# A change to a kernel

A Trainium2 kernel in Tile. Each change is traced through the code before it is run; then its result is given, and at the end why.

## The inputs

From the reference program:

~~~python
D_MODEL = 2048
BATCH = 1
SEQ = 256
DEPTH = 2
MIX_WIDTH = 2048
CONV_WIDTH = 1024
CONV_KERNEL = 31
MOBA_HEADS = 8
MOBA_HEAD_DIM = 128
MOBA_WIDTH = MOBA_HEADS * MOBA_HEAD_DIM
MOBA_BLOCK = 256
MOBA_TOPK = 3
MOBA_QCHUNK = 32
EVEN_IN = 3 * CONV_WIDTH + 4 * MOBA_WIDTH
DSA_HEADS = 16
DSA_HEAD_DIM = 128
DSA_WIDTH = DSA_HEADS * DSA_HEAD_DIM
Q_LORA = 512
KV_LORA = 256
IDX_HEADS = 16
IDX_DIM = 64
DSA_TOPK_MAX = 256
DSA_QCHUNK = 128
ODD_IN = Q_LORA + KV_LORA + IDX_DIM + IDX_HEADS + DSA_WIDTH
N_EVEN = (DEPTH + 1) // 2
N_ODD = DEPTH // 2
EPS = 1e-6
DEPTH_2 = 1
N_DN_HEADS = 8
DN_HEAD_DIM = 128
DN_WIDTH = N_DN_HEADS * DN_HEAD_DIM
N_FOURIER_GROUPS = 8
FOURIER_GROUP_DIM = 128
FOURIER_WIDTH = N_FOURIER_GROUPS * FOURIER_GROUP_DIM
CONV_WIDTH_2 = 5
CHUNK = 64
D_FF = 4 * D_MODEL
N_BRANCHES = 2
SPLIT_SIZES = (DN_WIDTH, DN_WIDTH, DN_WIDTH, DN_WIDTH, FOURIER_WIDTH, 4 * N_DN_HEADS, N_BRANCHES * D_MODEL)
IN_WIDTH = int(sum(SPLIT_SIZES))
def setup_inputs(seed=0):
    out = dict(first_inputs(seed))
    for name, value in second_inputs(seed + 1).items():
        if name != "x":
            out[name + "_2"] = value
    return out
def setup_inputs(seed=0):
    import zlib
    import numpy as np
    out = dict(_drawn_inputs(seed))
    spreads = {}
    factors = {'even_norm': 7.755,
     'even_b_glu': 8.0,
     'even_b_dw': 6.25,
     'even_conv_ln_g': 8.0,
     'even_conv_ln_b': 8.0,
     'even_b_pw': 7.255,
     'odd_norm': 4.294,
     'odd_q_norm': 5.846,
     'odd_kv_norm': 8.0,
     'odd_ik_ln_g': 5.805,
     'odd_ik_ln_b': 6.809,
     'g_mix_2': 4.341,
     'g_dn_head_2': 22.498,
     'g_mlp_2': 12.021,
     'g_final_2': 8.425}
    for name, (base, spread) in spreads.items():
        noise = np.random.default_rng([zlib.crc32(name.encode()), seed]).standard_normal(out[name].shape)
        drawn = base * np.exp(spread * noise) if base else spread * noise
        out[name] = jnp.asarray(drawn.astype(out[name].dtype))
    for name, factor in factors.items():
        out[name] = (out[name] * factor).astype(out[name].dtype)
    return out
~~~

## The kernel

This version passes the check below. Parts that the changes do not touch are left out, as marked.

~~~python
import math
from functools import partial
from contextlib import ExitStack
import numpy as np
import concourse.bass as bass
import concourse.tile as tile
from concourse import mybir
from concourse._compat import with_exitstack
F32 = mybir.dt.float32
F32R = mybir.dt.float32r
BF16 = mybir.dt.bfloat16
AF = mybir.ActivationFunctionType
ALU = mybir.AluOpType
AX = mybir.AxisListType
PSUM = bass.MemoryType.PSUM
P = 128
T = 256
D = 2048
EPS = 1e-6
EPS2 = 128 * EPS * EPS
NEG = -1e30
GONE = -3e38
RK, RB = 2, 5
WK, WB = 2, 3
PACE = 1.4
DB = 7
PACE2 = 0.57
Y1, Y2 = 8, 8
ORD = ((0, 1, 2, 3), (4, 5, 6, 7, 8, 9))
COLS = [
    ("even_norm", 16), ("b_glu", 16), ("b_dw", 8), ("ln_g", 8), ("ln_b", 8), ("b_pw", 8),
    ("odd_norm", 16), ("q_norm", 4), ("kv_norm", 2), ("ik_g", 1), ("ik_b", 1),
    ("final_norm", 16), ("g_mix", 16), ("g_mlp", 16), ("g_head", 1), ("w_dw", 248), ("conv_w", 120),
]
COL_AT = {}
_n = 0
for _k, _w in COLS:
    COL_AT[_k] = (_n, _w)
    _n += _w
NCOLS = _n
@with_exitstack
def body(ctx: ExitStack, tc: tile.TileContext, I, out, stop=None, dbg=None):
    nc = tc.nc
    cst = ctx.enter_context(tc.tile_pool(name="cst", bufs=1))
    wp = ctx.enter_context(tc.tile_pool(name="wp", bufs=3))
    act = ctx.enter_context(tc.tile_pool(name="act", bufs=4))
    tmp = ctx.enter_context(tc.tile_pool(name="tmp", bufs=2))
    pan = ctx.enter_context(tc.tile_pool(name="pan", bufs=2, space=PSUM))
    pms = ctx.enter_context(tc.tile_pool(name="pms", bufs=4, space=PSUM))
    g0 = cst.tile([P, 16], F32, name="g0")
    with tc.high_priority():
        nc.sync.dma_start(g0, I["cols"][:, 0:16])
    cols = cst.tile([P, NCOLS], F32, name="cols")
    nc.gpsimd.dma_start(cols, I["cols"])
    kons = cst.tile([P, 128 + 384], F32, name="kons")
    nc.gpsimd.dma_start(kons, I["kons"])
    ident = kons[:, 0:128]
    cmask = kons[:, 128:512]
    ones = cst.tile([P, P], F32, name="ones")
    nc.vector.memset(ones, 1.0)
    eps = cst.tile([P, 1], F32, name="eps")
    nc.vector.memset(eps, EPS)
    eps2 = cst.tile([P, 1], F32, name="eps2")
    nc.vector.memset(eps2, EPS2)
    def col(name, j, n=1):
        o, _ = COL_AT[name]
        return cols[:, o + j : o + j + n]
    blk = ExitStack()
    b1 = blk.enter_context(tc.tile_pool(name="b1", bufs=1))
    xres = b1.tile([P, 2, D], F32, name="xres")
    def ms(name, tag="ms"):
        return pms.tile([P, 512], F32, name=name, tag=tag, bufs=2)
    def mb(name):
        return ms(name, "mb")
    def ps_panel(name):
        return pan.tile([P, 2, 512], F32, name=name, tag="pan")
    aside, due = [], [0.0]
    def split_w(raw, nk, ncol, name):
        with tc.high_priority():
            hi = wp.tile([P, WK, 512], F32R, name=f"wh_{name}", tag="wh", bufs=WB)
            lo = wp.tile([P, WK, 512], F32R, name=f"wl_{name}", tag="wl", bufs=WB)
            h, l = hi[:, :nk, :ncol], lo[:, :nk, :ncol]
            nc.scalar.copy(h, raw)
            sub = nc.vector.tensor_sub(l, raw, h.bitcast(F32))
        if aside:
            with tc.issue_after(sub.ins):
                due[0] += PACE * nk
                while aside and due[0] >= 1:
                    due[0] -= 1
                    aside.pop(0)()
        if behind:
            with tc.issue_after(sub.ins):
                run_behind(PACE2 * nk)
        return h, l
    behind, paid = [], [0.0]
    def run_behind(us=None):
        paid[0] += us or 0
        while behind and (us is None or paid[0] > 0):
            try:
                paid[0] -= next(behind[0])
            except StopIteration:
                behind.pop(0)
        if not behind:
            paid[0] = 0.0
    def finish_aside():
        while aside:
            aside.pop(0)()
    uid = [0]
    here = [b1]
    def gemm(W, c0, ncol, kts, xs, mode, ps, before=None):
        n = len(kts)
        at = 0
        rk = 2 if before else RK
        for s in range(0, n, rk):
            grp = kts[s : s + rk]
            uid[0] += 1
            if before and s % 4 == 0:
                before(s // 4)
            with tc.high_priority():
                raw = wp.tile([P, RK, 512], F32, name=f"wr_{uid[0]}", tag="wr", bufs=RB)
                nc.sync.dma_start(
                    raw[:, : len(grp), :ncol],
                    W[grp[0] * P : (grp[-1] + 1) * P, c0 : c0 + ncol].rearrange(
                        "(k p) c -> p k c", p=P
                    ),
                )
            for u in range(0, len(grp), WK):
                sub = grp[u : u + WK]
                wh, wl = split_w(raw[:, u : u + len(sub), :ncol], len(sub), ncol, f"{uid[0]}_{u}")
                for k, kt in enumerate(sub):
                    xh, xl = xs(kt)
                    first, last = at == 0, at == n - 1
                    at += 1
                    if mode == "A":
                        for tt in range(2):
                            o = ps[:, tt, :ncol]
                            t0, t1 = tt * P, (tt + 1) * P
                            nc.tensor.matmul(o, xh[:, t0:t1], wh[:, k, :], start=first, stop=False)
                            nc.tensor.matmul(o, xh[:, t0:t1], wl[:, k, :], start=False, stop=False)
                            nc.tensor.matmul(o, xl[:, t0:t1], wh[:, k, :], start=False, stop=last)
                    else:
                        for j in range((ncol + P - 1) // P):
                            m = min(P, ncol - j * P)
                            o = ps[:m, j // 2, (j % 2) * T : (j % 2 + 1) * T]
                            c = slice(j * P, j * P + m)
                            st = first and j % 2 == 0
                            nc.tensor.matmul(o, wh[:, k, c], xh, start=st, stop=False, skip_group_check=True)
                            nc.tensor.matmul(o, wh[:, k, c], xl, start=False, stop=False, skip_group_check=True)
                            nc.tensor.matmul(o, wl[:, k, c], xh, start=False, stop=last, skip_group_check=True)
    def panel_pair(name, dt=F32R, tag="x"):
        h = act.tile([P, 4, T], dt, name=f"{name}h", tag=f"{tag}h")
        l = act.tile([P, 4, T], dt, name=f"{name}l", tag=f"{tag}l")
        return h, l
    def lookup(pairs):
        return lambda kt: (pairs[kt // 4][0][:, kt % 4, :], pairs[kt // 4][1][:, kt % 4, :])
    def split(hi, lo, src):
        nc.scalar.copy(hi, src)
        nc.vector.tensor_sub(lo, src, hi.bitcast(F32))
    def rsqrt_of(o, ss, n, add=EPS):
        uid[0] += 1
        w = ss.shape[1]
        pool = here[0] if w > 2 else tmp
        a = pool.tile([P, w], F32, name=f"rs_{uid[0]}", tag=f"rs{w}", bufs=1 if w > 2 else 2)
        nc.scalar.activation(o, ss, AF.Abs_reciprocal_sqrt, scale=1.0 / n, bias=eps if add == EPS else eps2)
        nc.vector.scalar_tensor_tensor(a, ss, n * add, o, ALU.add, ALU.mult)
        nc.vector.scalar_tensor_tensor(a, a, -0.5 / n, o, ALU.mult, ALU.mult)
        nc.vector.scalar_tensor_tensor(o, a, 1.5, o, ALU.add, ALU.mult)
    def row_bcast(r, name):
        rb = cst.tile([P, 512], F32, name=name, tag="rbc", bufs=2)
        ps = ms(f"{name}_ps")
        for tt in range(2):
            dg = tmp.tile([P, P], F32, name=f"{name}_dg{tt}", tag="dg")
            nc.vector.tensor_scalar(dg, ident, r[:, tt : tt + 1], None, op0=ALU.mult)
            nc.tensor.matmul(ps[:, tt * P : (tt + 1) * P], ones, dg, start=True, stop=True)
        nc.scalar.copy(rb[:, 0:T], ps[:, 0:T])
        nc.scalar.copy(rb[:, T : 2 * T], ps[:, 0:T])
        return rb
    def mul_rows(o, ps, rb):
        with tc.high_priority():
            nc.vector.tensor_tensor(
                o.rearrange("p (a b) t -> p a (b t)", a=2), ps, rb[:, None, :].to_broadcast([P, 2, 512]), op=ALU.mult
            )
# ... lines 183 to 199 left out
    def attend(name, qT, kT, v0, v1, bias, scale):
# ... lines 201 to 203 left out
        S = b1.tile([P, 384], F32, name=f"{name}_S", tag="att_s", bufs=2)
        nc.vector.tensor_add(S, s[:, 0:384], bias)
        m = b1.tile([P, 8], F32, name=f"{name}_m", tag="att_m", bufs=2)
        cut = (slice(0, 128), slice(128, 384))
        for tt in range(2):
            nc.vector.tensor_reduce(m[:, tt : tt + 1], S[:, cut[tt]], AX.X, ALU.max)
# ... lines 210 to 221 left out
        PT = b1.tile([P, 384], F32, name=f"{name}_PT", tag="att_p", bufs=2)
# ... lines 223 to 227 left out
    def out_proj(W, kts, xs, name, gain, res, old=None):
        old = old or (lambda tt, p: res[:, tt, p * 512 : (p + 1) * 512])
        ss = cst.tile([P, 2, 4], F32, name=f"{name}_ss", tag="ss", bufs=2)
        pairs = []
        for p in range(4):
            ps = ps_panel(f"{name}_{p}")
            gemm(W, p * 512, 512, kts, xs, "A", ps)
            c = slice(p * 512, (p + 1) * 512)
            for tt in range(2):
                nc.vector.tensor_add(res[:, tt, c], ps[:, tt, :], old(tt, p))
                sq = tmp.tile([P, 512], BF16, name=f"{name}_sq{p}{tt}", tag="sq")
                nc.scalar.activation(sq, res[:, tt, c], AF.Square, accum_out=ss[:, tt, p : p + 1])
            pr = panel_pair(f"{name}_x{p}")
            transposed_pair(pr, [res[:, 0, c], res[:, 1, c]], gain, 4 * p, 4)
            pairs.append(pr)
        return pairs, ss
    def rstd_of(ss, name, n=D):
        t = cst.tile([P, 2], F32, name=f"{name}_sum", tag="rsum", bufs=2)
        r = cst.tile([P, 2], F32, name=f"{name}_r", tag=f"{name}_r")
        nc.vector.tensor_reduce(t, ss, AX.X, ALU.add)
        rsqrt_of(r, t, n)
        return r
    def done(name, srcs):
        if stop == name:
            for o, s in srcs:
                nc.sync.dma_start(o, s)
            return True
        return False
    start = ExitStack()
    e0 = start.enter_context(tc.tile_pool(name="ev0", bufs=1))
    xp = []
    acc = e0.tile([P, 4, T], F32, name="sumsq")
    def load_x(p):
        raw = e0.tile([P, 4, T], F32, name=f"xraw{p}", tag="xraw", bufs=4)
        pr = panel_pair(f"x0_{p}")
        with tc.high_priority():
            nc.sync.dma_start(raw, I["xT"][:, 4 * p : 4 * p + 4, :])
            for j in range(4):
                g = g0[:, 4 * p + j : 4 * p + j + 1]
                nc.scalar.activation(pr[0][:, j, :], raw[:, j, :], AF.Copy, scale=g)
                nc.vector.scalar_tensor_tensor(
                    pr[1][:, j, :], raw[:, j, :], g, pr[0][:, j, :].bitcast(F32), ALU.mult, ALU.subtract
                )
        xp.append(pr)
        if p == 0:
            nc.scalar.activation(acc, raw, AF.Square)
        else:
            sq = e0.tile([P, 4, T], F32, name=f"xsq{p}", tag="xsq", bufs=2)
            nc.scalar.activation(sq, raw, AF.Square)
            nc.gpsimd.tensor_add(acc, acc, sq)
    K16 = list(range(16))
    xs = lookup(xp)
# ... lines 280 to 284 left out
    rb = cst.tile([P, 512], F32, name="ev_rb", tag="rbc", bufs=2)
    rsqrt_of(rb[:, 0:T], ps[:, 0:T], D)
    nc.scalar.copy(rb[:, T : 2 * T], rb[:, 0:T])
    rt = cst.tile([P, 2], F32, name="ev_rt")
# ... lines 289 to 294 left out
    with tc.tile_pool(name="ev", bufs=2) as ev:
        W = I["even_w_in"]
        u, cacc = [], []
        def tap(o, i, w):
            nc.vector.scalar_tensor_tensor(o, i, col("w_dw", w), o, ALU.mult, ALU.add)
        for p in range(2):
            ps = ps_a0 if p == 0 else ps_panel(f"aval{p}")
            if p:
                gemm(W, p * 512, 512, K16, xs, "B", ps)
            uv = ev.tile([P, 4, T], F32, name=f"u{p}", tag="u")
# ... lines 305 to 307 left out
            sg = ev.tile([P, 4, T], F32, name=f"sg{p}", tag="sg", bufs=1)
# ... lines 309 to 311 left out
            for j in range(4):
                nc.vector.scalar_tensor_tensor(
                    uv[:, j, :], uv[:, j, :], col("b_glu", 4 * p + j), sg[:, j, :], ALU.add, ALU.mult
                )
            u.append(uv)
            ca = ev.tile([P, 4, T], F32, name=f"ca{p}", tag="ca")
            for j in range(4):
# ... lines 319 to 322 left out
            for s in range(1, 31):
                for j in range(4):
                    aside.append(partial(tap, ca[:, j, s:], uv[:, j, : T - s], (4 * p + j) * 31 + 30 - s))
            cacc.append(ca)
        q, k, v, ag = [], [], [], []
        for lst, c0, nm in ((q, 3072, "q"), (k, 4096, "k")):
            for p in range(2):
                ps = ps_panel(f"e{nm}{p}")
                gemm(W, c0 + p * 512, 512, K16, xs, "B", ps)
                t = ev.tile([P, 4, T], F32, name=f"e{nm}_{p}", tag=f"e{nm}")
                mul_rows(t, ps, rb)
                lst.append(t)
        for p in range(2):
            ps = ps_panel(f"ev{p}")
            gemm(W, 5120 + p * 512, 512, K16, xs, "A", ps)
            t = ev.tile([P, 2, 512], F32, name=f"ev_{p}", tag="evv")
            for tt in range(2):
                nc.scalar.activation(t[:, tt, :], ps[:, tt, :], AF.Copy, scale=rt[:, tt : tt + 1])
            v.append(t)
        for tt in range(2):
            tc.keep_in_program_order(nc.sync.dma_start(xres[:, tt, :], I["x"][tt * P : (tt + 1) * P, :]))
# ... lines 344 to 350 left out
        for p in range(2):
            ps = ps_panel(f"agate{p}")
            gemm(W, 2048 + p * 512, 512, K16, xs, "B", ps)
            t = ev.tile([P, 4, T], F32, name=f"ag_{p}", tag="ag")
            mul_rows(t, ps, rb)
            nc.scalar.activation(t, t, AF.Silu)
            ag.append(t)
        finish_aside()
        cps = ms("ln_mu")
        for c in range(8):
            nc.tensor.matmul(cps[:, 0:T], ones, cacc[c // 4][:, c % 4, :], start=c == 0, stop=c == 7)
        mu = ev.tile([P, T], F32, name="ln_mu_sb", tag="mu", bufs=1)
# ... lines 363 to 370 left out
        rl = ev.tile([P, T], F32, name="ln_r", tag="mu", bufs=1)
        rsqrt_of(rl, vps[:, 0:T], 1024)
        cp = []
        for p in range(2):
# ... lines 375 to 380 left out
            ch = ev.tile([P, 4, T], F32R, name=f"ch{p}", tag="ek")
            cl = ev.tile([P, 4, T], F32R, name=f"cl{p}", tag="u")
            split(ch, cl, ca)
            cp.append((ch, cl))
        yp = [None] * 4
        for p in range(2):
            ps = ps_panel(f"bgate{p}")
            gemm(W, 6144 + p * 512, 512, K16, xs, "B", ps)
            t = ev.tile([P, 4, T], F32, name=f"bg_{p}", tag="sg", bufs=1)
# ... lines 390 to 392 left out
            yp[2 + p] = panel_pair(f"y0_{2 + p}", tag="y")
            split(*yp[2 + p], q[p])
        cs = lookup(cp)
        for p in range(2):
# ... lines 397 to 403 left out
            yp[p] = panel_pair(f"y0_{p}", tag="y")
            split(*yp[p], ag[p])
    xp, ss = out_proj(I["even_w_out"], K16[8:] + K16[:8], lookup(yp), "eo", lambda kt: col("odd_norm", kt), xres)
    if done("x1", [(out[tt * P : (tt + 1) * P, :], xres[:, tt, :]) for tt in range(2)]):
# ... lines 408 to 412 left out
    with tc.tile_pool(name="od", bufs=2) as od:
        W = I["odd_w_in"]
        ps = ps_panel("cq")
        gemm(W, 0, 512, K16, xs, "A", ps)
        st = od.tile([P, 24], F32, name="od_st", tag="st", bufs=1)
        def rms_scale(ps, c0, n, at):
            for tt in range(2):
                sq = tmp.tile([P, 512], BF16, name=f"lsq{at}{tt}", tag="sq")
                nc.scalar.activation(
                    sq[:, :n], ps[:, tt, c0 : c0 + n], AF.Square, scale=rt[:, tt : tt + 1],
                    accum_out=st[:, at + tt : at + tt + 1],
                )
            rsqrt_of(st[:, at + 2 : at + 4], st[:, at : at + 2], n)
            nc.vector.tensor_mul(st[:, at + 2 : at + 4], st[:, at + 2 : at + 4], rt)
            return st[:, at + 2 : at + 4]
        r = rms_scale(ps, 0, 512, 0)
        lat = od.tile([P, 2, 512], F32, name="cqn", tag="ok")
        for tt in range(2):
            nc.vector.tensor_scalar(lat[:, tt, :], ps[:, tt, :], r[:, tt : tt + 1], None, op0=ALU.mult)
        cqp = (od.tile([P, 4, T], F32R, name="cqh", tag="cqh", bufs=1),
               od.tile([P, 4, T], F32R, name="cql", tag="cql", bufs=1))
# ... lines 434 to 437 left out
        lat2 = od.tile([P, 2, 384], F32, name="ckvn", tag="ov")
        for tt in range(2):
            nc.vector.tensor_scalar(lat2[:, tt, 0:256], ps[:, tt, 0:256], r[:, tt : tt + 1], None, op0=ALU.mult)
        kvp = (od.tile([P, 2, T], F32R, name="kvh", tag="kvh", bufs=1),
               od.tile([P, 2, T], F32R, name="kvl", tag="kvl", bufs=1))
        iw = od.tile([P, 2, 16], F32, name="iw", tag="iw", bufs=1)
# ... lines 444 to 465 left out
        ikT = od.tile([P, T], F32, name="ikT", tag="ikT", bufs=1)
# ... lines 467 to 470 left out
        for p in range(2):
            ps = ps_panel(f"iq{p}")
            gemm(I["odd_w_iq"], p * 512, 512, [0, 1, 2, 3], cqs, "B", ps)
            t = od.tile([P, 4, T], F32, name=f"iq_{p}", tag="oq")
            nc.scalar.copy(t.rearrange("p (a b) t -> p a (b t)", a=2), ps)
            iq.append(t)
        sc = od.tile([P, 384], F32, name="sc", tag="sc", bufs=1)
        for h in range(16):
            t = iq[h // 8][:, (h % 8) // 2, :]
            b = (h % 2) * 64
            ps = (ms if h % 2 else mb)(f"ix{h}")
            nc.tensor.matmul(ps[:, 0:128], t[b : b + 64, 0:128], ikT[b : b + 64, 0:128], start=True, stop=True)
            nc.tensor.matmul(ps[:, 128:384], t[b : b + 64, 128:256], ikT[b : b + 64, :], start=True, stop=True)
            rl = b1.tile([P, 384], F32, name=f"rl{h}", tag="att_s", bufs=2)
            nc.scalar.activation(rl, ps[:, 0:384], AF.Relu)
            prev = cmask if h == 0 else sc
            for tt, c in ((0, slice(0, 128)), (1, slice(128, 384))):
                nc.vector.scalar_tensor_tensor(
                    sc[:, c], rl[:, c], iw[:, tt, h : h + 1], prev[:, c], ALU.mult, ALU.add
                )
        m8 = od.tile([P, 2, 8], F32, name="m8", tag="m8", bufs=1)
        for _ in range(8):
            for tt, c in ((0, slice(0, 128)), (1, slice(128, 384))):
                nc.vector.max(out=m8[:, tt, :], in_=sc[:, c])
                nc.vector.match_replace(out=sc[:, c], in_to_replace=m8[:, tt, :], in_values=sc[:, c], imm_value=GONE)
# ... lines 496 to 498 left out
        for p in range(4):
            ps = ps_panel(f"og{p}")
            gemm(W, 848 + p * 512, 512, K16, xs, "B", ps)
            t = od.tile([P, 4, T], F32, name=f"og_{p}", tag="sg", bufs=4)
            mul_rows(t, ps, rb)
            nc.scalar.activation(t, t, AF.Silu)
            sg.append(t)
        yp = []
        for p in range(4):
            ps = ps_panel(f"oq{p}")
            gemm(I["odd_w_qb"], p * 512, 512, [0, 1, 2, 3], cqs, "B", ps)
            q = od.tile([P, 4, T], F32, name=f"oq_{p}", tag="oq")
# ... lines 511 to 513 left out
            k = od.tile([P, 4, T], F32, name=f"ok_{p}", tag="ok")
# ... lines 515 to 517 left out
            v = od.tile([P, 2, 512], F32, name=f"ov_{p}", tag="ov")
            nc.scalar.copy(v, ps)
            pr = panel_pair(f"y1_{p}", tag="y")
            for j in range(4):
                o = attend(
# ... lines 523 to 525 left out
                nc.vector.tensor_mul(sg[p][:, j, :], o, sg[p][:, j, :])
                split(pr[0][:, j, :], pr[1][:, j, :], sg[p][:, j, :])
            yp.append(pr)
    mid = blk.enter_context(tc.tile_pool(name="mid", bufs=1))
    fnb = mid.tile([P, D], F32, name="fnb")
    nc.gpsimd.dma_start(fnb, I["final_norm"].partition_broadcast(P))
    fgm = cst.tile([P, 16], F32, name="fgm")
    nc.vector.tensor_mul(fgm, col("final_norm", 0, 16), col("g_mix", 0, 16))
# ... lines 534 to 537 left out
    dr = ctx.enter_context(tc.tile_pool(name="dr", bufs=1, space=bass.MemoryType.DRAM))
    x2d = dr.tile([P, 2, D], F32, name="x2d")
    rf = rstd_of(ss, "fin1")
    ss = cst.tile([P, 2, 4], F32, name="x2_ss", tag="ss", bufs=2)
    for p in range(4):
        c = slice(p * 512, (p + 1) * 512)
        for tt in range(2):
            nc.vector.scalar_tensor_tensor(xres[:, tt, c], xres[:, tt, c], rf[:, tt : tt + 1], fnb[:, c], ALU.mult, ALU.mult)
            sq = tmp.tile([P, 512], BF16, name=f"x2_sq{p}{tt}", tag="sq")
            nc.scalar.activation(sq, xres[:, tt, c], AF.Square, accum_out=ss[:, tt, p : p + 1])
        nc.gpsimd.dma_start(x2d[:, :, c], xres[:, :, c])
    r2 = rstd_of(ss, "mix")
    rt = cst.tile([P, 2], F32, name="b2_rt")
# ... lines 551 to 554 left out
    gated = dr.tile([8, P, 4, T], F32, name="gated")
    zd = dr.tile([2, P, 4, T], F32, name="zd")
    with tc.tile_pool(name="b2", bufs=1) as b2:
        here[0] = b2
        W = I["w_in_2"]
        k2 = b2.tile([P, 896], F32, name="k2")
        nc.gpsimd.dma_start(k2, I["kons2"][:, 0:896])
        tri = [k2[:, 0:384], k2[:, 384:768]]
        lv = [k2[:, 768:832], k2[:, 832:896]]
        k2r = b2.tile([P, 6, P], F32R, name="k2r")
        stage = b2.tile([P, 512], F32, name="k2_in", tag="ef", bufs=2)
        nc.gpsimd.dma_start(stage, I["kons2"][:, 896:1408])
        nc.scalar.copy(k2r[:, 0:4, :].rearrange("p a c -> p (a c)"), stage)
        nc.scalar.copy(k2r[:, 4, :], ones)
        nc.scalar.copy(k2r[:, 5, :], ident)
        strict, after = [k2r[:, 0, :], k2r[:, 1, :]], [k2r[:, 2, :], k2r[:, 3, :]]
        ones_r, ident_r = k2r[:, 4, :], k2r[:, 5, :]
        B, GS = 32, P * P + P
        scr = [dr.tile([16 * GS], F32, name=f"scr{i}") for i in range(3)]
        as_mats = lambda t: t.rearrange("(g e) -> g e", e=GS)[:, 0 : P * P].rearrange("g (p c) -> p g c", c=P)
        as_blocks = lambda t: t.rearrange("(n e) -> n e", e=GS // 4)[:, 0 : B * P].rearrange("n (j c) -> n j c", c=P)[:, :, 0:B]
        zero = b2.tile([P, 4, T], F32, name="zero", tag="pre", bufs=2).rearrange("p a t -> p (a t)")
        nc.gpsimd.memset(zero, 0.0)
        for t in scr[1:]:
            for c0 in range(0, 16 * GS // P, 688):
                nc.gpsimd.dma_start(t.rearrange("(p c) -> p c", p=P)[:, c0 : c0 + 688], zero[:, 0:688])
        adt = b2.tile([P, 32], F32, name="adt")
        nc.gpsimd.dma_start(adt, I["adt"].partition_broadcast(P))
        lnb = b2.tile([P, 2, 16], F32, name="lnb")
        dech = b2.tile([P, 2, 16], F32R, name="dech")
        decl = b2.tile([P, 2, 16], F32, name="decl")
        def ef(name, shape=(P, 512), dt=F32):
            return b2.tile(list(shape), dt, name=name, tag="ef", bufs=2)
        def de(name, shape=(P, 512)):
            return b2.tile(list(shape), F32, name=name, tag="de", bufs=4)
        def dslot(name, dt=F32):
            return b2.tile([P, 4, T], dt, name=name, tag="d", bufs=DB)
        def projected(c0, name):
            ps = ps_panel(name)
            gemm(W, c0, 512, K16, xs, "B", ps)
            pre = b2.tile([P, 4, T], F32, name=f"{name}_pre", tag="pre", bufs=2)
            mul_rows(pre, ps, rb)
            return pre
        def convolved(c0, ft0, name):
            pre = projected(c0, name)
            cv = dslot(f"{name}_cv")
            for j in range(4):
                nc.scalar.activation(cv[:, j, :], pre[:, j, :], AF.Copy, scale=col("conv_w", (ft0 + j) * 5 + 2))
            for s in (0, 1, 3, 4):
                o = s - 2
                a, b = max(0, -o), T - max(0, o)
                for j in range(4):
                    nc.vector.scalar_tensor_tensor(
                        cv[:, j, a:b], pre[:, j, a + o : b + o], col("conv_w", (ft0 + j) * 5 + s), cv[:, j, a:b],
                        ALU.mult, ALU.add,
                    )
            nc.scalar.activation(cv, cv, AF.Silu)
            return cv
        def decays():
# ... lines 614 to 621 left out
            w = b2.tile([P, 6, 2, 32], F32, name="soft")
# ... lines 623 to 636 left out
            ea = b2.tile([P, 16], F32, name="ealog")
# ... lines 638 to 640 left out
            )
            split(dech, decl, c[:, :, 0:16])
        def delta(hf, q, k, v):
            n = f"d{hf}"
            yt = lambda name, tag: act.tile([P, 4, T], F32, name=name, tag=tag)
# ... lines 646 to 655 left out
            kn = b2.tile([P, 4, 8], F32, name=f"{n}_kn", tag="kn", bufs=2)
# ... lines 657 to 665 left out
            V = dslot(f"{n}_V").rearrange("p a (b c) -> p (a b c)", b=2).rearrange("p (t f) -> p t f", t=2)
            for tt in range(2):
# ... lines 668 to 670 left out
                for h in range(4):
                    c = slice(h * P, (h + 1) * P)
                    nc.scalar.activation(V[:, tt, c], ps[:, c], AF.Copy, scale=w[:, 4 * tt + h : 4 * tt + h + 1])
                yield 1.0
            Rd = [b2.tile([P, 4, 384], F32, name=f"{n}_R{d}", tag="R", bufs=2) for d in range(2)]
            Aw = [b2.tile([P, 4, 384], F32, name=f"{n}_A{d}", tag="A", bufs=2) for d in range(2)]
            diag = [Rd[0][:, :, 128:384], Rd[1][:, :, 0:256]]
            diag = [t.rearrange("p h (u c) -> p h u c", u=2) for t in diag]
            off = [Rd[0][:, :, 0:128], Rd[1][:, :, 256:384]]
            cuts = ((slice(0, 256), slice(256, 384)), (slice(0, 128), slice(128, 384)))
            for h in range(4):
                G = de(f"{n}_G{h}")
                H = de(f"{n}_H{h}")
                for t, o in ((k, G), (q, H)):
# ... lines 685 to 690 left out
                    for jt in range(2):
                        c = slice(jt * T, (jt + 1) * T)
                        nc.scalar.activation(o[:, c], ps[:, c], AF.Copy, scale=s_[:, 4 * jt + h : 4 * jt + h + 1])
                    yield 0.6
                for d in range(2):
                    hd = d * 8 + 4 * hf + h
                    cut = cuts[d]
                    gm = []
                    for w in (dech.bitcast(F32), decl):
                        g = b2.tile([P, 384], F32R, name=f"{n}_gm{h}{d}{len(gm)}", tag="gm", bufs=3)
                        for tt in range(2):
                            nc.scalar.activation(g[:, cut[tt]], tri[d][:, cut[tt]], AF.Copy, scale=w[:, tt, hd : hd + 1])
                        gm.append(g)
                        yield 0.5
                    ps = mb(f"{n}_D{h}{d}")
                    far, at, dg = (
                        (slice(256, 384), slice(0, 128), slice(128, 384)) if d == 0
                        else (slice(0, 128), slice(256, 384), slice(0, 256))
                    )
                    for g in gm:
                        nc.tensor.matmul(ps[:, 0:384], strict[d], g, start=g is gm[0], stop=False, skip_group_check=True)
                    for g in gm:
                        nc.tensor.matmul(ps[:, at], ones_r, g[:, far], start=False, stop=False, skip_group_check=True)
                    nc.tensor.matmul(
# ... lines 715 to 717 left out
                    F = de(f"{n}_F{h}{d}", (P, 384))
                    for tt in range(2):
                        nc.scalar.activation(F[:, cut[tt]], ps[:, cut[tt]], AF.Exp, bias=lnb[:, tt, hd : hd + 1])
                    c = slice(d * P, d * P + 384)
                    nc.vector.tensor_mul(Rd[d][:, h, :], F, G[:, c])
                    nc.vector.tensor_mul(Aw[d][:, h, :], F, H[:, c])
                    yield 0.7
            o = dslot(f"{n}_o")
            nc.scalar.activation(o, q, AF.Square, scale=(P * EPS) ** 0.5)
            yield 1.0
            mats = [as_mats(t) for t in scr]
            for d in range(2):
                for u in range(2):
                    nc.gpsimd.dma_start(mats[0][:, d * 8 + u : (d + 1) * 8 : 2, :], diag[d][:, :, u, :])
            flat = lambda t: t.rearrange("p a t -> p (a t)")
            N, S, U = flat(yt(f"{n}_N", "yh")), flat(yt(f"{n}_S", "yl")), flat(yt(f"{n}_U", "yh"))
            sq3 = lambda t, a=0, b=64: t[a:b, :].rearrange("p (j i) -> p j i", j=B)
            nc.gpsimd.dma_start(sq3(N, 0, 32), as_blocks(scr[0])[0:32])
            nc.gpsimd.dma_start(sq3(U, 32, 64), as_blocks(scr[0])[32:64])
            nc.vector.tensor_copy(sq3(N, 32, 64), sq3(U, 32, 64).rearrange("p j i -> p i j"))
            nc.gpsimd.memset(S[0:64, :], 0.0)
            nc.gpsimd.memset(S[0:64, 0 : B * B : B + 1], 1.0)
            yield Y1
            N3, S3, U3 = sq3(N), sq3(S), sq3(U)
# ... lines 742 to 749 left out
            for t, lo, hi in ((scr[1], S, U), (scr[2], U, S)):
                nc.gpsimd.dma_start(as_blocks(t)[0:32], sq3(lo, 0, 32))
                nc.gpsimd.dma_start(as_blocks(t)[32:64], sq3(hi, 32, 64))
            yield 1.1
            X, Tr = [], []
            for d in range(2):
                for lst, m, tag in ((X, mats[1], "yh"), (Tr, mats[2], "yl")):
                    t = flat(yt(f"{n}_{tag}{d}", tag)).rearrange("p (g c) -> p g c", c=P)
                    nc.gpsimd.dma_start(t, m[:, d * 8 : (d + 1) * 8, :])
                    lst.append(t)
            yield Y2
            four = lambda t: t.rearrange("p (g c) -> p g c", c=P)
            eight = lambda t: t.rearrange("p (g c) -> p g c", c=64)
            pairs_ = lambda t: t.rearrange("p g (w x c) -> p g w x c", w=2, x=2)
            for d in range(2):
# ... lines 765 to 771 left out
                Z = flat(yt(f"{n}_Z{d}", "yl")).rearrange("p (g c) -> p g c", c=P)
                nc.gpsimd.memset(pairs_(Z)[:, :, :, 1 - x, :], 0.0)
                nc.vector.tensor_tensor(
                    pairs_(Z)[:, :, :, x, :], eight(zp).rearrange("p g (w c) -> p g w c", w=2),
# ... lines 776 to 779 left out
                for g in range(8):
                    nc.tensor.matmul(
                        eight(xp_)[:, g, :], Z[:, g, :], pairs_(X[d])[:, g, :, 1 - x, :], start=True, stop=True
                    )
                s, a0 = slice(64 * d, 64 * d + 64), (0, 96)[d]
                tp_ = mb(f"{n}_tz{d}")
                t8 = tp_[:, 0:256].rearrange("p (g c) -> p g c", c=32)
# ... lines 787 to 791 left out
                v4 = pairs_(X[d])[:, :, :, 1 - x, :]
                nc.vector.tensor_tensor(v4, v4, eight(xp_).rearrange("p g (w c) -> p g w c", w=2), op=ALU.subtract)
                yield 1.0
                r = slice(64 * (1 - d), 64 * (1 - d) + 64)
                zp = mb(f"{n}_z2{d}")
                for g in range(8):
                    nc.tensor.matmul(
                        eight(zp)[r, g, :], R8(g)[s, r], Tr[d][s, g, s], start=True, stop=True
                    )
                Z2 = flat(yt(f"{n}_Y{d}", "yl")).rearrange("p (g c) -> p g c", c=P)
                nc.scalar.copy(Z2[r, :, 0:64], eight(zp)[r])
                yield 0.5
                xp_ = mb(f"{n}_x2{d}")
                for g in range(8):
                    nc.tensor.matmul(
                        eight(xp_)[s, g, :], Z2[r, g, 0:64], X[d][r, g, r], start=True, stop=True
                    )
                nc.vector.tensor_tensor(X[d][s, :, r], X[d][s, :, r], eight(xp_)[s], op=ALU.subtract)
                yield 0.6
            Ws = []
            for d in range(2):
                ws = [None, None]
                for step in range(2):
                    tt = step if d == 0 else 1 - step
                    src = V[:, tt, :]
                    if step:
                        yp_ = mb(f"{n}_y{d}")
                        for h in range(4):
                            nc.tensor.matmul(
                                four(yp_)[:, h, :], off[d][:, h, :], four(ws[1 - tt])[:, h, :], start=True, stop=True
                            )
                        src = ef(f"{n}_v{d}")
                        nc.vector.tensor_tensor(src, V[:, tt, :], yp_, op=ALU.subtract)
                        yield 0.6
                    wp_ = mb(f"{n}_w{d}{tt}")
                    for h in range(4):
                        nc.tensor.matmul(
                            four(wp_)[:, h, :], X[d][:, 2 * h + tt, :], src[:, h * P : (h + 1) * P], start=True, stop=True
                        )
                    ws[tt] = de(f"{n}_W{d}{tt}")
                    nc.scalar.copy(ws[tt], wp_)
                    yield 0.5
                Ws.append(ws)
            for a in range(2):
                ps = mb(f"{n}_O{a}")
                for e in range(2):
                    h = 2 * a + e
                    oc = ps[:, e * T : (e + 1) * T]
                    o0, o1 = oc[:, 0:128], oc[:, 128:256]
                    jobs = (
                        (0, 0, o1, Aw[0][:, h, 0:128]),
                        (0, 0, o0, Aw[0][:, h, 128:256]),
                        (0, 1, o1, Aw[0][:, h, 256:384]),
                        (1, 0, o0, Aw[1][:, h, 0:128]),
                        (1, 1, o1, Aw[1][:, h, 128:256]),
                        (1, 1, o0, Aw[1][:, h, 256:384]),
                    )
                    for i, (d, tt, dst, rhs) in enumerate(jobs):
                        nc.tensor.matmul(
                            dst, Ws[d][tt][:, h * P : (h + 1) * P], rhs, start=e == 0 and i == 0, stop=i == 5,
                            skip_group_check=True,
                        )
                sq = ef(f"{n}_osq{a}")
                nc.scalar.activation(sq, ps, AF.Square, scale=P ** -0.5)
                yield 0.6
                sp = mb(f"{n}_oss{a}")
                nc.tensor.matmul(sp, ones, sq, start=True, stop=False)
                nc.tensor.matmul(
                    sp, ones, o[:, 2 * a : 2 * a + 2, :].rearrange("p a t -> p (a t)"), start=False, stop=True
                )
                r = ef(f"{n}_or{a}")
                rsqrt_of(r, sp, 1, EPS2)
                nc.vector.scalar_tensor_tensor(
                    o[:, 2 * a : 2 * a + 2, :].rearrange("p a t -> p (a t)"), ps, col("g_head", 0), r, ALU.mult, ALU.mult
                )
                yield 2.6
            os_.append(o)
        def gate(p):
            g = projected(5152 + p * 512, f"g{p}")
            nc.scalar.activation(g, g, AF.Sigmoid)
            nc.gpsimd.dma_start(gated[p], g)
        def zgate(p):
            z = projected(3072 + p * 512, f"z{p}")
            nc.scalar.activation(z, z, AF.Silu)
            nc.gpsimd.dma_start(zd[p], z)
        os_ = []
        for hf in range(2):
            q = convolved(hf * 512, 4 * hf, f"q{hf}")
            k = convolved(1024 + hf * 512, 8 + 4 * hf, f"k{hf}")
            v = convolved(2048 + hf * 512, 16 + 4 * hf, f"v{hf}")
            if hf == 0:
                decays()
            behind.append(delta(hf, q, k, v))
            for p in ORD[hf]:
                (gate if p < 8 else lambda p: zgate(p - 8))(p)
        run_behind()
        dft = []
        for nm, tag, b, c in (("t", "A", 2, slice(0, 1024)), ("d", "gm", 3, slice(1024, 1280))):
            n = c.stop - c.start
            src = b2.tile([P, n], F32, name=f"dft_{nm}", tag="pre", bufs=2)
            nc.gpsimd.dma_start(src, I["dft"][:, c])
            pr = [b2.tile([P, n], F32R, name=f"dft_{nm}{i}", tag=tag, bufs=b) for i in range(2)]
            split(*pr, src)
            dft.append(pr)
        def thrice(o, a, b, start, stop):
            nc.tensor.matmul(o, a[0], b[0], start=start, stop=False)
            nc.tensor.matmul(o, a[0], b[1], start=False, stop=False)
            nc.tensor.matmul(o, a[1], b[0], start=False, stop=stop)
        def fourier(p, f):
            pr = (dslot(f"fr{p}h", F32R), dslot(f"fr{p}l", F32R))
            for g in range(4):
                xc = ms(f"xc{p}{g}")
                X2 = [ef(f"X2{p}{g}{i}", dt=F32R) for i in range(2)]
                for tt in range(2):
                    c = slice(tt * T, (tt + 1) * T)
                    thrice(xc[:, c], [t[:, g, tt * P : (tt + 1) * P] for t in f], dft[1], True, True)
                    r = rt[:, tt : tt + 1]
                    nc.scalar.activation(X2[0][:, c], xc[:, c], AF.Copy, scale=r)
                    nc.vector.scalar_tensor_tensor(X2[1][:, c], xc[:, c], r, X2[0][:, c].bitcast(F32), ALU.mult, ALU.subtract)
                fo = mb(f"fo{p}{g}")
                for i in range(4):
                    c = slice(i * P, (i + 1) * P)
                    thrice(
                        fo[:, 0:T], [t[:, c] for t in X2], [t[:, i * T : (i + 1) * T] for t in dft[0]], i == 0, i == 3
                    )
                split(pr[0][:, g, :], pr[1][:, g, :], fo[:, 0:T])
            frp.append(pr)
        fs, frp, opp = [], [], []
        for p in range(2):
            ps = ps_panel(f"f{p}")
            gemm(W, 4096 + p * 512, 512, K16, xs, "B", ps)
            f = [b2.tile([P, 4, T], F32R, name=f"f{p}_{i}", tag=("R", "pre")[p], bufs=2) for i in range(2)]
            a, b = (t.rearrange("p (a b) t -> p a (b t)", a=2) for t in f)
            split(a, b, ps)
            fs.append(f)
        fourier(0, fs[0])
        for p in range(2):
            z = act.tile([P, 4, T], F32, name=f"z{p}_back", tag="yh")
            nc.sync.dma_start(z, zd[p])
            nc.vector.tensor_mul(os_[p], os_[p], z)
            pr = panel_pair(f"op{p}")
            split(*pr, os_[p])
            opp.append(pr)
        yp = []
        for p in range(4):
            t = []
            for i, (w, pairs, nm) in enumerate((("w_dn_up_2", opp, "a"), ("w_fourier_2", frp, "f"))):
                ps = ps_panel(f"y{nm}{p}")
                gemm(I[w], p * 512, 512, list(range(8)), lookup(pairs), "B", ps)
                if (p, i) == (0, 0):
                    fourier(1, fs[1])
                g = b2.tile([P, 4, T], F32, name=f"gb{nm}{p}", tag="pre", bufs=2)
                nc.sync.dma_start(g, gated[4 * i + p])
                nc.vector.tensor_tensor(
                    g.rearrange("p (a b) t -> p a (b t)", a=2), ps, g.rearrange("p (a b) t -> p a (b t)", a=2), op=ALU.mult
                )
                t.append(g)
            nc.vector.tensor_add(t[0], t[0], t[1])
            pr = panel_pair(f"y2_{p}", tag="y")
            split(*pr, t[0])
            yp.append(pr)
        if stop == "mix":
            return
    mp = ctx.enter_context(tc.tile_pool(name="mp", bufs=1))
    xres = mp.tile([P, 2, D], F32, name="xres2")
    def old_x(tt, p):
        if tt == 0:
            old_x.t = mp.tile([P, 2, 512], F32, name=f"x2_{p}", tag="x2", bufs=2)
            nc.sync.dma_start(old_x.t, x2d[:, :, p * 512 : (p + 1) * 512])
        return old_x.t[:, tt, :]
    xp, ss = out_proj(I["w_o_2"], K16, lookup(yp), "wo", lambda kt: col("g_mlp", kt), xres, old_x)
    if done("x3", [(out[tt * P : (tt + 1) * P, :], xres[:, tt, :]) for tt in range(2)]):
        return
    xs = lookup(xp)
    rm = rstd_of(ss, "mlp")
    rm2 = cst.tile([P, 2], F32, name="rm2")
    nc.vector.tensor_mul(rm2, rm, rm)
    def up(g, p):
        n = f"u{g}{p}"
        ps = ps_panel(n)
        gemm(I["w_mlp_up_2"], (4 * g + p) * 512, 512, K16, xs, "B", ps)
        r = mp.tile([P, 4, T], F32, name=f"{n}_r", tag="relu", bufs=2)
        nc.scalar.activation(r.rearrange("p (a b) t -> p a (b t)", a=2), ps, AF.Relu)
        nc.vector.tensor_mul(r, r, r)
        if g % 2 == 0:
            pr = panel_pair(n, tag="y")
        else:
            pr = (mp.tile([P, 4, T], F32R, name=f"{n}h", tag="hh", bufs=4),
                  mp.tile([P, 4, T], F32R, name=f"{n}l", tag="hl", bufs=4))
        split(*pr, r)
        return pr
    fs = cst.tile([P, 2, 4], F32, name="fs", tag="ss", bufs=2)
    def down(g, p, hs):
        ps = ps_panel(f"dn{g}{p}")
        base = 16 * g
        gemm(I["w_mlp_down_2"], p * 512, 512, [base + i for i in range(16)], lambda kt: hs(kt - base), "A", ps)
        c = slice(p * 512, (p + 1) * 512)
        for tt in range(2):
            nc.vector.scalar_tensor_tensor(
                xres[:, tt, c], ps[:, tt, :], rm2[:, tt : tt + 1], xres[:, tt, c], ALU.mult, ALU.add
            )
            if g == 3:
                sq = tmp.tile([P, 512], BF16, name=f"fsq{p}{tt}", tag="sq")
                nc.scalar.activation(sq, xres[:, tt, c], AF.Square, accum_out=fs[:, tt, p : p + 1])
    cur = [up(0, p) for p in range(4)]
    for g in range(4):
        nxt = []
        for p in range(4):
            if g < 3:
                nxt.append(up(g + 1, p))
            down(g, p, lookup(cur))
        cur = nxt
    r = rstd_of(fs, "last")
    for p in range(4):
        c = slice(p * 512, (p + 1) * 512)
        gb = mp.tile([P, 512], F32, name=f"gf_bc{p}", tag="gf", bufs=4)
        nc.gpsimd.dma_start(gb, I["g_final"][c].partition_broadcast(P))
        for tt in range(2):
            nc.vector.scalar_tensor_tensor(xres[:, tt, c], xres[:, tt, c], r[:, tt : tt + 1], gb, ALU.mult, ALU.mult)
            nc.sync.dma_start(out[tt * P : (tt + 1) * P, c], xres[:, tt, c])
def _consts():
    ident = np.eye(P)
    i = np.arange(P)[:, None]
    j = np.arange(256)[None, :]
    m0 = np.where(j[:, :128] <= i, 0.0, NEG)
    m1 = np.where(j <= i + 128, 0.0, NEG)
    kons = np.concatenate([ident, m0, m1], axis=1)
    c = np.arange(P)[None, :]
    iu, il, one = (i <= c) * 1.0, (i >= c) * 1.0, np.ones((P, P))
    half = np.arange(64)[None, :] // 32 * 2
    l0, l1 = (i // 32 == half + 1) * 1.0, (i // 32 == half) * 1.0
# ... lines 1023 to 1031 left out
    angd = 2 * np.pi * (np.outer(d, d) % P) / P
    dft = np.concatenate([ct[0], st[0], ct[1], st[1], np.cos(angd), np.sin(angd)], axis=1)
    return {k: np.ascontiguousarray(v, dtype=np.float32) for k, v in (("kons", kons), ("kons2", kons2), ("dft", dft))}
def layouts(inp):
    a = {k: np.asarray(v) for k, v in inp.items()}
# ... lines 1037 to 1063 left out
def kernel(**inputs):
# ... lines 1065 to 1068 left out
    aps = {
        k: nc.dram_tensor(f"in_{k}", v.shape, mybir.dt.from_np(v.dtype), kind="ExternalInput").ap()
        for k, v in arrays.items()
    }
    out = nc.dram_tensor("out_0", (1, T, D), F32, kind="ExternalOutput").ap()
# ... lines 1074 to 1078 left out
~~~

## The check

Each version is built for the chip and then run in the instruction-level simulator with its race detector on. The run must end, and the outputs must be finite and agree with the reference within bounds. A version can fail by a data race, a semaphore race, a deadlock, NaN or inf, wrong values, a read of memory that it has not written, or a refusal by the build. The simulator fills memory that was never written with NaN and refuses most reads of bytes that still belong to an earlier tile. Tile gives a tile its slot at its first write; tiles of one tag take their slots in the order in which the code first writes them, while other ready work may be reordered; a deadlock over slots is found when the kernel is built.

## Change 1, to the kernel above

~~~diff
--- before.py
+++ after.py
@@ -24,7 +24,7 @@
 WK, WB = 2, 3
 PACE = 1.4
 DB = 7
-PACE2 = 0.57
+PACE2 = 0.45
 Y1, Y2 = 8, 8
 ORD = ((0, 1, 2, 3), (4, 5, 6, 7, 8, 9))
 COLS = [
@@ -884,15 +884,6 @@
             behind.append(delta(hf, q, k, v))
             for p in ORD[hf]:
                 (gate if p < 8 else lambda p: zgate(p - 8))(p)
-        run_behind()
-        dft = []
-        for nm, tag, b, c in (("t", "A", 2, slice(0, 1024)), ("d", "gm", 3, slice(1024, 1280))):
-            n = c.stop - c.start
-            src = b2.tile([P, n], F32, name=f"dft_{nm}", tag="pre", bufs=2)
-            nc.gpsimd.dma_start(src, I["dft"][:, c])
-            pr = [b2.tile([P, n], F32R, name=f"dft_{nm}{i}", tag=tag, bufs=b) for i in range(2)]
-            split(*pr, src)
-            dft.append(pr)
         def thrice(o, a, b, start, stop):
             nc.tensor.matmul(o, a[0], b[0], start=start, stop=False)
             nc.tensor.matmul(o, a[0], b[1], start=False, stop=False)
@@ -924,6 +915,15 @@
             a, b = (t.rearrange("p (a b) t -> p a (b t)", a=2) for t in f)
             split(a, b, ps)
             fs.append(f)
+        run_behind()
+        dft = []
+        for nm, tag, b, c in (("t", "A", 2, slice(0, 1024)), ("d", "gm", 3, slice(1024, 1280))):
+            n = c.stop - c.start
+            src = b2.tile([P, n], F32, name=f"dft_{nm}", tag="pre", bufs=2)
+            nc.gpsimd.dma_start(src, I["dft"][:, c])
+            pr = [b2.tile([P, n], F32R, name=f"dft_{nm}{i}", tag=tag, bufs=b) for i in range(2)]
+            split(*pr, src)
+            dft.append(pr)
         fourier(0, fs[0])
         for p in range(2):
             z = act.tile([P, 4, T], F32, name=f"z{p}_back", tag="yh")
~~~

### Trace

1. The hunks, in order.
   - Hunk 1: `PACE2` goes from 0.57 to 0.45. It changes how much of `delta` `run_behind(PACE2 * nk)` emits behind each `split_w`.
   - Hunk 2 removes `run_behind()` and the `dft` build from before `thrice`. The build uses `src` in tag "pre" (bufs=2), pairs in tags "A" (2) and "gm" (3), and gpsimd DMAs.
   - Hunk 3 puts the same block after the loop that fills `fs` and before `fourier(0, fs[0])`. That loop uses two `ps_panel` tiles and tags "R" and "pre", bufs=2 each.

2. Pace. A 16-tile gemm paid 16 * 0.57 = 9.12 and now pays 7.2. From the first append to the second there are four gates and three `convolved` calls, 7 * 7.2 = 50.4. After the second append come six more gemms, 43.2, and then the two `f` gemms, 14.4. Any remainder is drained by `run_behind()` with `us` None, whose loop runs until `behind` is empty. The generators run one after another from `behind[0]`, so only the position of the emission shifts. No part of `delta` is dropped.

3. Names. Does anything read `dft` before it is built? `thrice` takes operands only, and `fourier` reads `dft[1]` and `dft[0]` when called. The first call, `fourier(0, fs[0])`, comes after the moved block. `os_` is read in the z loop, also after `run_behind()`. Both names are bound in time.

4. Tag "R". `delta(1)` writes `Rd[0]` and `Rd[1]` in its per-head loop. The printed costs of that loop are 4 * (2*0.6 + 2*(0.5+0.5+0.7)) = 18.4, with a few units before it. Some costs of `delta` are in left-out lines, so its exact position at the `f` loop cannot be fixed. Suppose `Rd` is written but its `off[d]` reads are emitted later. Then `f0_0` and `f0_1` wait for those two slots. Does `delta` in turn need `f0`?
   - Its products go through `ms` and `mb` tiles, which are separate from `pan`.
   - The `issue_after` edges point at the subtractions of the `f1` gemm. That gemm takes the other `pan` slot and needs only `xs` and weights.
   
   On the printed lines `delta` can finish and free "R", so this is a delay and not a cycle.

5. Tag "pre" before the `f` loop. The last two `projected` tiles are those of `zgate(0)` and `zgate(1)`, numbers 8 and 9 of `ORD[1]`. Each ends its life at `nc.gpsimd.dma_start(zd[p], z)`. Both slots therefore become free without help from later code.

6. Tag "pre" in the `f` loop, by hand.
   - p = 0: `tag=("R", "pre")[p]` gives "R" for both tiles.
   - p = 1: it gives "pre" for both `f1_0` and `f1_1`. `split(a, b, ps)` writes both, and the two tiles fill the two slots of "pre".
   
   Both are kept in `fs[1]`.

7. The moved block then runs. For `nm` = "t", `src = b2.tile([P, n], F32, name=f"dft_{nm}", tag="pre", bufs=2)` is the third "pre" tile in this stretch. Its first write is `nc.gpsimd.dma_start(src, I["dft"][:, c])`. By order within the tag it comes after `f1_0` and `f1_1`, so it needs one of them released.

8. When is either released? The only reader is `fourier(1, fs[1])`, through `[t[:, g, tt * P : (tt + 1) * P] for t in f]`, called inside the `yp` loop at `(p, i) == (0, 0)`. Its first product is `thrice(xc[:, c], ..., dft[1], True, True)`, which reads the pair split from `src` of `dft_d`. That `src` is a "pre" tile too, placed behind `dft_t`.

9. The circle closes:
   - `dft_t` waits for the slot of `f1_0`.
   - `f1_0` is held until the matmuls of `fourier(1)` have read it.
   - Those matmuls wait for `dft[1]`, whose `src` `dft_d` must take a "pre" slot after `dft_t`.
   
   Could another slot help? "pre" is bufs=2 everywhere in `b2`, and both are held. Could `dft_t` go first by reordering? Tiles of one tag are first written in code order, so it stays behind `f1_0` and `f1_1`. In the old order both `src` tiles were used up by their `split` before `f1` was written, which kept the circle open.

10. The remaining places. The pairs in "A" and "gm" come after the full drain of `delta`, so their earlier holders have all their readers emitted. The `gb` tiles in "pre" come later still. The largest shapes per tag do not grow: "pre" stays at 4 KiB and "R" at 6 KiB, so space is unchanged. The operands and engines in the block are as before, so no instruction is newly illegal.

11. Weighing. The "R" question stays open in timing only. The "pre" circle depends on neither the pace nor the left-out lines and stands on every schedule. It would be met when the scheduler allots slots during the build, before any value is computed. The forecast is a deadlock over the slots of "pre".

Verdict before the run: it deadlocks (chance of passing: 3 in 100).

### Result

The version deadlocked.

~~~text
DeadlockException: Deadlock detected!
Tile dft_t_13879 (needed by I-13880, InstDMACopy from kernel.py::923) is waiting for a slot of tag 'pre' of pool 'b2' (bufs=2); all of that tag's slots are held by f1_0_13630, f1_1_13631.
Tile wh_443_0_14350 (needed by I-14352, InstTensorCopy from kernel.py::83) is waiting for a slot of tag 'wh' of pool 'wp' (bufs=3); all of that tag's slots are held by wh_440_0_14260, wh_441_0_14290, wh_442_0_14320.
Tile wr_448_14511 (needed by I-14512, InstDMACopy from kernel.py::121) is waiting for a slot of tag 'wr' of pool 'wp' (bufs=5); all of that tag's slots are held by wr_443_14348, wr_444_14387, wr_445_14417, wr_446_14447, wr_447_14477.
If the tiles on a line above must be live at the same time, raise bufs= for their tag or give some of them another tag.
  line 1074, in kernel: with tile.TileContext(nc) as tc:
~~~

## Trying a fix

Steps 6 to 9 found it: `dft_t_13879` waits in tag 'pre' (bufs=2), held by `f1_0_13630` and `f1_1_13631`. Both `src` tiles need slots freed without `fourier(1)`; tag "d" has the same 4 KiB size and a drained `delta`, and leaves the moved block in place.

~~~diff
--- before.py
+++ after.py
@@ -920,5 +920,5 @@
         for nm, tag, b, c in (("t", "A", 2, slice(0, 1024)), ("d", "gm", 3, slice(1024, 1280))):
             n = c.stop - c.start
-            src = b2.tile([P, n], F32, name=f"dft_{nm}", tag="pre", bufs=2)
+            src = b2.tile([P, n], F32, name=f"dft_{nm}", tag="d", bufs=DB)
             nc.gpsimd.dma_start(src, I["dft"][:, c])
             pr = [b2.tile([P, n], F32R, name=f"dft_{nm}{i}", tag=tag, bufs=b) for i in range(2)]
~~~

After the drain only the two tiles in `os_` need later readers among the seven "d" slots, so `dft_t` and `dft_d` find room and `split` frees them. The four `fr` tiles then make six live at most. Space does not grow. The remaining risk is `f0` taking "R" before the `Rd` tiles of `delta(1)`, which rests partly on left-out costs; the message lists no waiter in "R", so a pass is likely. Chance of passing: 92 in 100.

The patched version passed the check.

The run confirms the forecast, on the simulator and not on a chip: moving `src` to tag "d" cures the fault. It also shows `f0` in "R" passing at the new pace. The changed pace and the late position of the block stay, so no part of the change is given up. A tag of its own for `src` would also break the circle, but its 4 KiB does not fit in the space left; that was not tried.

## Why change 1 failed

The rule is the one stated with the check: tiles of one tag are first written in the order of the code. When all slots of its tag are held, a late tile can therefore take one only when an earlier holder's last reader does not depend on it. Before the change the block stood ahead of the `f` loop, and `split(*pr, src)`, the last reader of each source, needed nothing from the second `f` pair, so that pair could wait for its slots and get them.

On a chip. The build stops while the instructions are being ordered, so no program exists and nothing reaches a chip.

The trace in hindsight. The forecast of a deadlock was right, and steps 6 to 9 decided it.

One slip is harmless: step 8 calls `fourier(1, fs[1])` the only reader, though the `tensor_sub` inside `split(a, b, ps)` also reads `f1_0`. It is not the last reader, so the slot stays held. The recounts hold: 16 * 0.45 = 7.2, 7 * 7.2 = 50.4, 6 * 7.2 = 43.2, 2 * 7.2 = 14.4, and 4 * (2 * 0.6 + 2 * 1.7) = 18.4. A [P, 4, T] F32 tile is 4 KiB and a [P, 4, 384] one is 6 KiB.

Step 4 rested partly on left-out costs in `delta`. The patched version keeps `f0` in "R" at the new pace and passes, which bears out its reading that no cycle forms there. The trace left unmentioned the 'wh' and 'wr' backlog, which is likely prefetched weights stalled behind the circle.

To carry over. When a block that takes slots of a tag is moved past other tiles of that tag, count the slots held at its new place and check whether the holders' last reader needs what the moved block produces.
